# A change to a kernel

A Trainium2 kernel in Tile. Each change is traced through the code before it is run; then its result is given, and at the end why.

## The inputs

From the reference program:

~~~python
D_MODEL = 1024
BATCH = 1
SEQ = 1024
DEPTH = 1
GRID_W = 64
HEAD_DIM = 64
N_Q_HEADS = 8
N_KV_HEADS = 2
GQA_GROUP = N_Q_HEADS // N_KV_HEADS
ATTN_WIDTH = N_Q_HEADS * HEAD_DIM
KV_WIDTH = N_KV_HEADS * HEAD_DIM
Q_BLOCK = 128
AXIAL_DIM = HEAD_DIM // 2
ROPE_THETA = 10000.0
CHUNK = 128
N_GROUPS = 8
GMLP_WIDTH = 512
GROUP_DIM = GMLP_WIDTH // N_GROUPS
N_BRANCHES = 2
EPS = 1e-6
IN_SIZES = (ATTN_WIDTH, KV_WIDTH, KV_WIDTH, ATTN_WIDTH,
            GMLP_WIDTH, GMLP_WIDTH, GMLP_WIDTH, N_BRANCHES * D_MODEL)
IN_WIDTH = sum(IN_SIZES)
IN_SPLITS = tuple(int(s) for s in np.cumsum(IN_SIZES)[:-1])
kernel_name = "hybrid_gqa_axialrope_gmlp_gated_merge"
_drawn_inputs = setup_inputs
def setup_inputs(seed: int = 0) -> dict:
    key = jax.random.key(seed)
    ks = jax.random.split(key, 16)
    L = DEPTH
    nrm = lambda k, shape, fan: jax.random.normal(k, shape, jnp.float32) * (fan ** -0.5)
    return {
        "x": jax.random.normal(ks[0], (BATCH, SEQ, D_MODEL), jnp.float32),
        "norm_gain": 1.0 + 0.05 * jax.random.normal(ks[1], (L, D_MODEL), jnp.float32),
        "w_in": nrm(ks[2], (L, D_MODEL, IN_WIDTH), D_MODEL),
        "q_gain": 1.0 + 0.05 * jax.random.normal(ks[3], (L, HEAD_DIM), jnp.float32),
        "k_gain": 1.0 + 0.05 * jax.random.normal(ks[4], (L, HEAD_DIM), jnp.float32),
        "w_proj_attn": nrm(ks[5], (L, ATTN_WIDTH, D_MODEL), ATTN_WIDTH),
        "ln_v_gain": 1.0 + 0.05 * jax.random.normal(ks[6], (L, GMLP_WIDTH), jnp.float32),
        "ln_v_bias": 0.02 * jax.random.normal(ks[7], (L, GMLP_WIDTH), jnp.float32),
        "w_spatial": nrm(ks[8], (L, N_GROUPS, CHUNK, CHUNK), CHUNK),
        "b_spatial": 1.0 + 0.05 * jax.random.normal(ks[9], (L, N_GROUPS, CHUNK), jnp.float32),
        "w_proj_gmlp": nrm(ks[10], (L, GMLP_WIDTH, D_MODEL), GMLP_WIDTH),
        "b_merge": 0.02 * jax.random.normal(ks[11], (L, N_BRANCHES, D_MODEL), jnp.float32),
        "w_out": nrm(ks[12], (L, D_MODEL, D_MODEL), D_MODEL),
        "final_gain": 1.0 + 0.05 * jax.random.normal(ks[13], (D_MODEL,), jnp.float32),
    }
def setup_inputs(seed=0):
    import zlib
    import numpy as np
    out = dict(_drawn_inputs(seed))
    spreads = {}
    factors = {'q_gain': 8.0,
     'k_gain': 8.0,
     'w_proj_attn': 3.203,
     'ln_v_gain': 5.473,
     'ln_v_bias': 29.435,
     'b_spatial': 5.721,
     'b_merge': 8.0}
    for name, (base, spread) in spreads.items():
        noise = np.random.default_rng([zlib.crc32(name.encode()), seed]).standard_normal(out[name].shape)
        drawn = base * np.exp(spread * noise) if base else spread * noise
        out[name] = __import__('jax').numpy.asarray(drawn.astype(out[name].dtype))
    for name, factor in factors.items():
        out[name] = (out[name] * factor).astype(out[name].dtype)
    return out
~~~

## The kernel

This version passes the check below.

~~~python
import math
from contextlib import ExitStack
import concourse.bass as bass
import concourse.tile as tile
from concourse import mybir
from concourse.masks import make_identity
from concourse._compat import with_exitstack
F32 = mybir.dt.float32
F32R = mybir.dt.float32r
F16 = mybir.dt.float16
AF = mybir.ActivationFunctionType
ALU = mybir.AluOpType
AX = mybir.AxisListType
P = 128
NT = 8
D = 1024
EPS = 1e-6
PSCALE = 32768.0
GELU_C = math.sqrt(2.0 / math.pi)
W_VIN, W_Q, W_KV, W_TR, W_PROJ, W_OUT = 0, 4, 8, 10, 38, 46
C_GAIN, C_BM, C_LNG, C_LNB, C_BSP, C_QG, C_QGS, C_KG, C_KGS, C_COS, C_SIN, C_END = (
    0, 8, 24, 28, 32, 544, 608, 672, 736, 800, 1312, 1824)
@with_exitstack
def hybrid_block_kernel(
    ctx: ExitStack,
    tc: tile.TileContext,
    x: bass.AP,
    xT: bass.AP,
    wall: bass.AP,
    cst: bass.AP,
    fgr: bass.AP,
    wsp: bass.AP,
    out: bass.AP,
):
    nc = tc.nc
    act, dve, pool, pe = nc.scalar, nc.vector, nc.gpsimd, nc.tensor
    sb = ctx.enter_context(tc.tile_pool(name="sb", bufs=1))
    ps = ctx.enter_context(tc.tile_pool(name="ps", bufs=1, space=bass.MemoryType.PSUM))
    BUFS = {"xh": 8, "xl": 8, "T16": 3, "P": 2, "p16": 2, "ptr": 4, "og": 2, "rB": 1}
    def t4(tag, name, dt=F32, shape=(P, 1024)):
        return sb.tile(list(shape), dt, tag=tag, bufs=BUFS[tag], name=name)
    def t2(name, dt=F32):
        return sb.tile([P, 512], dt, tag="t2", bufs=4, name=name)
    def t8(tag, bufs, name, dt=F32R):
        return sb.tile([P, 2, 1024], dt, tag=tag, bufs=bufs, name=name)
    def small(name, n=1):
        return sb.tile([P, n], F32, tag=f"sm{n}", bufs=8 if n == 1 else 3, name=name)
    def const(shape, name, dt=F32):
        return sb.tile(shape, dt, tag=name, bufs=1, name=name)
    def ps_s(name):
        return ps.tile([P, 1024], F32, tag="S", bufs=2, name=name)
    def ps_o(name):
        return ps.tile([P, 512], F32, tag="o", bufs=2, name=name)
    def ps_z(name):
        return ps.tile([P, 512], F32, tag="z", bufs=2, name=name)
    def ps_oz(i, name):
        return (ps_z if i % 2 else ps_o)(name)
    def H(h):
        return slice(512 * h, 512 * h + 512)
    def C(c):
        return slice(128 * c, 128 * c + 128)
    def heads(ap):
        return ap.rearrange("p (h d) -> p h d", d=64)
    mhalf = const([P, 16], "mhalf")
    dve.memset(mhalf, -0.5)
    warm = const([P, 1], "warm")
    act.activation(warm, mhalf[:, 0:1], AF.Exp)
    cs = const([P, C_BSP], "cs")
    gain = cs[:, C_GAIN:C_GAIN + 8]
    ident = t2("ident")[:, 0:P]
    make_identity(nc, ident)
    identr = const([P, P], "identr", F32R)
    dve.tensor_copy(identr, ident)
    ones = t2("ones")[:, 0:P]
    dve.memset(ones, 1.0)
    def hi_part(eng, hi, raw):
        if eng is pool:
            pool.tensor_scalar(out=hi, in0=raw, scalar1=1.0, scalar2=1.0, op0=ALU.mult, op1=ALU.mult)
        elif eng is act:
            act.copy(hi, raw)
        else:
            dve.tensor_copy(hi, raw)
    def split(hi, lo, raw, eng, eng_lo=dve):
        hi_part(eng, hi, raw)
        eng_lo.tensor_tensor(out=lo, in0=raw, in1=hi.bitcast(F32), op=ALU.subtract)
    def load_w(i, half):
        raw = sb.tile([P, 512], F32, tag="wraw", bufs=3, name=f"wraw{i}{half}")
        nc.sync.dma_start(out=raw, in_=wall[i, :, H(half)])
        return raw
    def stream_w(i, half, eng=pool, eng_lo=dve):
        raw = load_w(i, half)
        hi = sb.tile([P, 512], F32R, tag="wh", bufs=3, name=f"wh{i}{half}")
        lo = sb.tile([P, 512], F32R, tag="wl", bufs=3, name=f"wl{i}{half}")
        split(hi, lo, raw, eng, eng_lo)
        return hi, lo
    def power_rstd(dst, ssq, n, inv):
        dve.tensor_scalar(out=dst, in0=ssq, scalar1=inv, scalar2=EPS, op0=ALU.mult, op1=ALU.add)
        pool.tensor_tensor(out=dst, in0=dst, in1=mhalf[:, 0:n], op=ALU.pow)
    xh, xl = [], []
    xsq = t4("rB", "xsq")
    def load_x(dt):
        raw = t4("T16", f"xraw{dt}")
        hi = t4("xh", f"xh{dt}", F32R)
        lo = t4("xl", f"xl{dt}", F32R)
        for r in ([H(0), H(1)] if dt == 0 else [slice(0, 1024)]):
            nc.sync.dma_start(out=raw[:, r], in_=xT[C(dt), r])
        if dt == 0:
            nc.scalar.dma_start(out=cs, in_=cst[:, 0:C_BSP])
        for r in ([H(0), H(1)] if dt == 0 else [slice(0, 1024)]):
            act.activation(hi[:, r], raw[:, r], AF.Copy, scale=gain[:, dt:dt + 1])
            dve.scalar_tensor_tensor(out=lo[:, r], in0=raw[:, r], scalar=gain[:, dt:dt + 1], in1=hi[:, r].bitcast(F32),
                                     op0=ALU.mult, op1=ALU.subtract)
        xh.append(hi)
        xl.append(lo)
        return raw
    def add_square(dt, raw):
        if dt == 0:
            act.activation(xsq, raw, AF.Square)
        else:
            sq = t4("og", f"xsq{dt}")
            act.activation(sq, raw, AF.Square)
            pool.tensor_tensor(out=xsq, in0=xsq, in1=sq, op=ALU.add)
    def mm3(o, ah, al, bh, bl, start, stop):
        pe.matmul(o, ah, bh, start=start, stop=False)
        pe.matmul(o, ah, bl, start=False, stop=False)
        pe.matmul(o, al, bh, start=False, stop=stop)
    kvb = [ps_oz(b, f"kv{b}") for b in range(4)]
    for i in range(4):
        for j in range(2):
            dt = 2 * i + j
            raw = load_x(dt)
            if j == 0:
                wh, wl = stream_w(W_KV + i // 2, i % 2)
            r = slice(256 * j, 256 * j + 256)
            for tt in range(NT):
                o = kvb[tt // 2][:, 256 * (tt % 2):256 * (tt % 2) + 256]
                mm3(o, xh[dt][:, C(tt)], xl[dt][:, C(tt)], wh[:, r], wl[:, r],
                    dt == 0 and tt % 2 == 0, dt == 7 and tt % 2 == 1)
            add_square(dt, raw)
    kn = t4("T16", "kn")
    vn = t4("og", "vn")
    for b in range(4):
        src = kvb[b].rearrange("p (t e) -> p t e", e=256)
        r = slice(256 * b, 256 * b + 256)
        act.copy(kn[:, r].rearrange("p (t e) -> p t e", e=128), src[:, :, 0:128])
        dve.tensor_copy(vn[:, r].rearrange("p (t e) -> p t e", e=128), src[:, :, 128:256])
    def nat_weights(first, dts):
        ws = []
        for dt in dts:
            raw = load_w(first + dt // 2, dt % 2)
            if dt % 2 == 0:
                hi = t4("P" if dt < 4 else "p16", f"nh{first}{dt}", F32R)
                lo = t4("ptr", f"nl{first}{dt}", F32R)
            split(hi[:, H(dt % 2)], lo[:, H(dt % 2)], raw, pool)
            ws.append((hi[:, H(dt % 2)], lo[:, H(dt % 2)]))
        return ws
    def nat_group(name, g, ws):
        sp = ps_s(f"{name}{g}")
        for dt in range(8):
            for k in range(2):
                c = C(2 * g + k)
                mm3(sp[:, H(k)], xh[dt][:, c], xl[dt][:, c], ws[dt][0], ws[dt][1], dt == 0, dt == 7)
        return sp
    wv = nat_weights(W_VIN, range(8))
    ssp = ps_z("ssx")
    for tt in range(NT):
        pe.matmul(ssp[:, 2 * tt:2 * tt + 2], xsq[:, C(tt)], ones[:, 0:2], start=True, stop=True)
    rstd = const([P, NT], "rstd")
    power_rstd(rstd, ssp[:, 0:16].rearrange("p (t k) -> p t k", k=2)[:, :, 0], NT, 1.0 / D)
    bmh = const([P, 16], "bmh")
    dve.tensor_scalar(out=bmh, in0=cs[:, C_BM:C_BM + 16], scalar1=0.5, scalar2=None, op0=ALU.mult)
    rstdh = const([P, NT], "rstdh")
    dve.tensor_scalar(out=rstdh, in0=rstd, scalar1=0.5, scalar2=None, op0=ALU.mult)
    rsq = const([P, NT], "rsq")
    dve.tensor_tensor(out=rsq, in0=rstd, in1=rstd, op=ALU.mult)
    wsh = t4("og", "wsh", F32R)
    wsl = t4("og", "wsl", F32R)
    wsr = []
    for h in range(2):
        raw = sb.tile([P, 512], F32, tag="wraw", bufs=3, name=f"wspr{h}")
        wsr.append(raw)
        nc.sync.dma_start(out=raw, in_=wsp[:, H(h)])
        split(wsh[:, H(h)], wsl[:, H(h)], raw, pool)
    bsp = t2("bsp")
    nc.sync.dma_start(out=bsp, in_=cst[:, C_BSP:C_BSP + 512])
    bterm = const([P, 4, 128], "bterm")
    for h in range(2):
        pt = ps_o(f"wsum{h}")
        pe.matmul(pt, ones, wsr[h], start=True, stop=True)
        for t in (2 * h, 2 * h + 1):
            for g2 in range(2):
                rows = slice(64 * g2, 64 * g2 + 64)
                dve.scalar_tensor_tensor(
                    out=bterm[rows, t, :], in0=pt[rows, C(2 * (t % 2) + g2)], scalar=cs[rows, C_LNB + t:C_LNB + t + 1],
                    in1=bsp[rows, C(t)], op0=ALU.mult, op1=ALU.add)
    rB = t4("rB", "rB")
    for hh in range(2):
        dg = t2(f"dg{hh}")
        for k in range(4):
            tt = 4 * hh + k
            dve.tensor_scalar(out=dg[:, C(k)], in0=identr.bitcast(F32), scalar1=rstdh[:, tt:tt + 1], scalar2=None, op0=ALU.mult)
        pt = ps_oz(hh, f"rb{hh}")
        pe.matmul(pt, ones, dg, start=True, stop=True)
        act.copy(rB[:, H(hh)], pt)
    def gelu_of_half(w, t):
        act.activation(t, w, AF.Square, scale=2.0)
        pool.tensor_scalar(out=t, in0=t, scalar1=0.044715, scalar2=1.0, op0=ALU.mult, op1=ALU.add)
        pool.tensor_tensor(out=t, in0=t, in1=w, op=ALU.mult)
        act.activation(t, t, AF.Tanh, scale=2.0 * GELU_C)
        dve.scalar_tensor_tensor(out=t, in0=t, scalar=1.0, in1=w, op0=ALU.add, op1=ALU.mult)
    def v_post(c, w):
        g = t2(f"vg{c}")
        gelu_of_half(w, g)
        st = small(f"st{c}", 6)
        dve.bn_stats(st, g)
        mv = small(f"mv{c}", 2)
        dve.bn_aggr(mv, st)
        rs = small(f"rs{c}")
        power_rstd(rs, mv[:, 1:2], 1, 1.0)
        dve.tensor_scalar(out=g, in0=g, scalar1=mv[:, 0:1], scalar2=rs, op0=ALU.subtract, op1=ALU.mult)
        vh = sb.tile([P, 512], F32R, tag="wh", bufs=3, name=f"vh{c}")
        vl = sb.tile([P, 512], F32R, tag="wl", bufs=3, name=f"vl{c}")
        split(vh, vl, g, act)
        return vh, vl
    def spatial(c, vhl):
        vh, vl = vhl
        for hp in range(2):
            pt = ps_oz(hp, f"sp{c}{hp}")
            for k in range(2):
                t = 2 * hp + k
                r = slice(256 * t, 256 * t + 256)
                mm3(pt[:, 256 * k:256 * k + 256], vh[:, C(t)], vl[:, C(t)], wsh[:, r], wsl[:, r], True, True)
            p3 = pt.rearrange("p (k i) -> p k i", k=2)
            for g2 in range(2):
                rows = slice(64 * g2, 64 * g2 + 64)
                act.copy(vm[rows, 2 * hp:2 * hp + 2, C(c)], p3[rows, :, C(g2)])
    def head_norm(src, tmp, t0, n, name):
        act.activation(tmp, src, AF.Square)
        f = small(name, 16)
        f3 = f.rearrange("p (t h) -> p t h", t=n)
        bc = [P, n, 16 // n]
        dve.tensor_reduce(out=f, in_=heads(tmp), axis=AX.X, op=ALU.add)
        dve.tensor_tensor(out=f3, in0=f3, in1=rsq[:, t0:t0 + n, None].broadcast_to(bc), op=ALU.mult)
        power_rstd(f, f, 16, 1.0 / 64)
        dve.tensor_tensor(out=f3, in0=f3, in1=rstd[:, t0:t0 + n, None].broadcast_to(bc), op=ALU.mult)
        dve.tensor_tensor(out=heads(src), in0=heads(src), in1=f[:, :, None].broadcast_to([P, 16, 64]), op=ALU.mult)
    def rope(src, tmp, A, B, n, nh):
        for k in range(n if nh > 2 else nh):
            def pick(ap, shared):
                v = ap.rearrange("p (t h a b c) -> p t h a b c", t=n, h=nh, a=2, b=2)
                return v[:, k] if nh > 2 else v[:, :, k]
            s5, t5 = pick(src, False), pick(tmp, False)
            b5 = B.rearrange("p t (a b c) -> p t a b c", a=2, b=2)
            b5 = b5[:, k:k + 1] if nh > 2 else b5
            for b in range(2):
                pool.tensor_tensor(out=t5[:, :, :, b, :], in0=s5[:, :, :, 1 - b, :],
                                   in1=b5[:, :, :, b, :].broadcast_to([P, 8, 2, 16]), op=ALU.mult)
        s4 = src.rearrange("p (t h d) -> p t h d", t=n, h=nh)
        dve.tensor_tensor(out=s4, in0=s4, in1=A[:, :, None, :].broadcast_to([P, n, nh, 64]), op=ALU.mult)
        dve.tensor_tensor(out=src, in0=src, in1=tmp, op=ALU.add)
    def q_post(g, qst):
        tmp = t4("og", f"qtmp{g}")
        head_norm(qst, tmp, 2 * g, 2, f"qf{g}")
        rope(qst, tmp, Aq[:, 2 * g:2 * g + 2], Bq[:, 2 * g:2 * g + 2], 2, 8)
        q4 = qst.rearrange("p (t h d) -> p t h d", h=8, d=64)
        for k in range(2):
            tt = 2 * g + k
            qs = t4("ptr", f"qs{tt}", F32R).rearrange("p (h d) -> p h d", d=128)
            act.copy(qs[:, :, 0:64], q4[:, k])
            dve.tensor_tensor(out=qs[:, :, 64:128], in0=q4[:, k], in1=qs[:, :, 0:64].bitcast(F32), op=ALU.subtract)
            for hh in range(2):
                pt = ps_o(f"qtp{tt}{hh}").bitcast(F32R)
                for h in range(4):
                    pe.transpose(pt[:, C(h)], qs[:, 4 * hh + h, :], identr)
                for i in range(2):
                    act.copy(qT[2 * hh + i][:, :, C(tt)],
                             pt[:, 256 * i:256 * i + 256].bitcast(F32).rearrange("p (h t) -> p h t", t=128))
    vm = sb.tile([P, 4, 1024], F32, tag="vm", bufs=1, name="vm")
    vst = {}
    def v_group(g):
        sp = nat_group("v", g, wv)
        for k in range(2):
            c = 2 * g + k
            if c % 4 == 0:
                vst["t"] = t8("qT", 4, f"vst{c}", F32)
            vst[c] = vst["t"][:, c % 4 // 2, H(c % 2)]
            act.activation(vst[c], sp[:, H(k)], AF.Copy, scale=rstdh[:, c:c + 1])
    def v_finish(g):
        for c in (2 * g, 2 * g + 1):
            spatial(c, v_post(c, vst[c]))
    v_group(0)
    v_group(1)
    v_finish(0)
    ktmp = t4("T16", "ktmp")
    rtk = t8("qT", 4, "rtk", F32)
    tq = t4("T16", "tabq")
    tabq = [tq[:, H(i)] for i in range(2)]
    nc.sync.dma_start(out=rtk[:, 0, :], in_=cst[:, C_COS:C_END])
    gq = t2("gq")
    nc.sync.dma_start(out=gq[:, 0:256], in_=cst[:, C_QG:C_QG + 256])
    dve.tensor_scalar(out=gq[:, 0:128], in0=gq[:, 0:128], scalar1=0.125, scalar2=None, op0=ALU.mult)
    for tab, o in (((rtk[:, 1, H(0)], rtk[:, 1, H(1)]), 128), (tabq, 0)):
        for half in range(2):
            pool.tensor_tensor(
                out=heads(tab[half]), in0=heads(rtk[:, 0, H(half)]),
                in1=gq[:, None, o + 64 * half:o + 64 * half + 64].broadcast_to([P, 8, 64]),
                op=ALU.mult)
    Aq, Bq = (heads(t) for t in tabq)
    Ak, Bk = (heads(rtk[:, 1, H(i)]) for i in range(2))
    vS = sb.tile([P, 8, 2, 128], F32R, tag="vS", bufs=1, name="vS")
    kT = sb.tile([P, 4, 1024], F32R, tag="kT", bufs=1, name="kT")
    v3 = vn.rearrange("p (t e) -> p t e", e=128)
    pool.tensor_tensor(out=v3, in0=v3, in1=rstd[:, :, None].broadcast_to([P, 8, 128]), op=ALU.mult)
    v4 = vn.rearrange("p (t h d) -> p t h d", h=2, d=64)
    act.copy(vS[:, :, :, 0:64], v4)
    dve.tensor_tensor(out=vS[:, :, :, 64:128], in0=v4, in1=vS[:, :, :, 0:64].bitcast(F32), op=ALU.subtract)
    head_norm(kn, ktmp, 0, 8, "kf")
    rope(kn, ktmp, Ak, Bk, 8, 2)
    kr4 = kn.rearrange("p (t v d) -> p t v d", v=2, d=64)
    for tt in range(NT):
        kd = t2(f"kd{tt}", F32R).rearrange("p (v s e d) -> p v s e d", v=2, s=2, e=2)
        pt = ps_oz(tt, f"ktp{tt}").bitcast(F32R)
        for v in range(2):
            src = kr4[:, tt, v, None, :].broadcast_to([P, 2, 64])
            act.copy(kd[:, v, 0], src)
            dve.tensor_tensor(out=kd[:, v, 1], in0=src, in1=kd[:, v, 0].bitcast(F32), op=ALU.subtract)
            for s in range(2):
                pe.transpose(pt[:, C(2 * v + s)], kd[:, v, s].rearrange("p e d -> p (e d)"), identr)
        act.copy(kT[:, :, C(tt)], pt.bitcast(F32).rearrange("p (s k) -> p s k", k=128))
    v_group(2)
    v_finish(1)
    v_group(3)
    v_finish(2)
    wq = nat_weights(W_Q, range(8))
    qsts = {}
    qT = None
    for g in range(4):
        sp = nat_group("q", g, wq)
        if g == 0:
            v_finish(3)
            for t in range(4):
                m3 = vm[:, t, :].rearrange("p (c i) -> p c i", i=128)
                dve.scalar_tensor_tensor(out=m3, in0=m3, scalar=cs[:, C_LNG + t:C_LNG + t + 1],
                                         in1=bterm[:, t:t + 1, :].broadcast_to([P, 8, 128]),
                                         op0=ALU.mult, op1=ALU.add)
        qsts[g] = t4("T16", f"qst{g}")
        act.copy(qsts[g], sp)
        if g == 1:
            qT = [t8("qT", 4, f"qT{j}") for j in range(4)]
        if g:
            q_post(g - 1, qsts[g - 1])
    q_post(3, qsts[3])
    def z_mm(o, ws, h):
        for dt in range(8):
            wh, wl = ws[dt // 4]
            pe.matmul(o, wh[:, C(dt % 4)], xh[dt][:, H(h)], start=(dt == 0), stop=False)
            pe.matmul(o, wh[:, C(dt % 4)], xl[dt][:, H(h)], start=False, stop=False)
            pe.matmul(o, wl[:, C(dt % 4)], xh[dt][:, H(h)], start=False, stop=(dt == 7))
    def silu2(zp, h, name):
        w = t2(f"{name}w")
        dve.tensor_tensor(out=w, in0=zp, in1=rB[:, H(h)], op=ALU.mult)
        t = t2(f"{name}t")
        act.activation(t, w, AF.Tanh)
        dve.scalar_tensor_tensor(out=t, in0=t, scalar=1.0, in1=w, op0=ALU.add, op1=ALU.mult)
        return t
    def fill_u(et, h, ws):
        zp = ps_z(f"u{et}{h}")
        z_mm(zp, ws, h)
        w = t2(f"uw{et}{h}")
        dve.tensor_tensor(out=w, in0=zp, in1=rB[:, H(h)], op=ALU.mult)
        t = t2(f"ut{et}{h}")
        gelu_of_half(w, t)
        pool.tensor_tensor(out=vm[:, et, H(h)], in0=vm[:, et, H(h)], in1=t, op=ALU.mult)
    def fill_b(et, h, ws):
        zp = ps_z(f"gb{et}{h}")
        z_mm(zp, ws, h)
        t = silu2(zp, h, f"gb{et}{h}")
        pool.tensor_tensor(out=vm[:, et, H(h)], in0=vm[:, et, H(h)], in1=t, op=ALU.mult)
    og, gat = {}, {}
    def fill_a(et, h, ws):
        zp = ps_z(f"ga{et}{h}")
        z_mm(zp, ws, h)
        t = silu2(zp, h, f"ga{et}{h}")
        pool.tensor_tensor(out=t, in0=t, in1=og[et][:, H(h)], op=ALU.mult)
        if h == 0:
            gat[et] = t8("qT", 4, f"gat{et}")
        split(gat[et][:, 0, H(h)], gat[et][:, 1, H(h)], t, act)
    T16 = {}
    WENG = (act, pool)
    PLENG = (pool, pool, act, act)
    def scores(j, qt, h):
        sp = ps_s(f"s{j}{qt}{h}")
        v = j // 2
        qs = qT[j][:, h, C(qt)]
        for hf in range(2):
            pe.matmul(sp[:, H(hf)], qs, kT[:, 2 * v, H(hf)], start=True, stop=False)
            pe.matmul(sp[:, H(hf)], qs, kT[:, 2 * v + 1, H(hf)], start=False, stop=True)
        nm = small(f"nm{j}{qt}{h}")
        dve.tensor_reduce(out=nm, in_=sp, axis=AX.X, op=ALU.max, negate=True)
        Pt = t4("P", f"P{j}{qt}{h}")
        rsum = small(f"rsum{j}{qt}{h}")
        act.activation(Pt, sp, AF.Exp, bias=nm, accum_out=rsum)
        ri = small(f"ri{j}{qt}{h}")
        dve.tensor_scalar(out=ri, in0=rsum, scalar1=1.0 / PSCALE, scalar2=None, op0=ALU.mult)
        dve.reciprocal(ri, ri)
        p16 = t4("p16", f"p16{j}{qt}{h}", F16, (P, 2048))
        pool.tensor_scalar(out=p16[:, 0:1024], in0=Pt, scalar1=ri, scalar2=1.0, op0=ALU.mult, op1=ALU.mult)
        dve.scalar_tensor_tensor(out=p16[:, 1024:2048], in0=Pt, scalar=ri, in1=p16[:, 0:1024],
                                 op0=ALU.mult, op1=ALU.subtract)
        T = t4("T16", f"T{j}{qt}{h}", F16, (P, 16, 128))
        nc.sync.dma_start_transpose(T, p16)
        T16[j, qt, h] = T
    def mix(j, qt):
        v = j // 2
        ot = ps_o(f"o{j}{qt}")
        for a in range(2):
            ph = t4("ptr", f"ph{j}{qt}{a}", F32R).rearrange("p (k h q) -> p k h q", h=2, q=128)
            pl = t4("ptr", f"pl{j}{qt}{a}", F32R).rearrange("p (k h q) -> p k h q", h=2, q=128)
            for h in range(2):
                T = T16[j, qt, h]
                act.copy(ph[:, :, h, :], T[:, 4 * a:4 * a + 4, :])
                hi_part(PLENG[2 * a + h], pl[:, :, h, :], T[:, 8 + 4 * a:12 + 4 * a, :])
            for k in range(4):
                kt = 4 * a + k
                for p, last in ((ph, False), (pl, kt == 7)):
                    pe.matmul(ot[:, 0:256], vS[:, kt, v, :], p[:, k].rearrange("p h q -> p (h q)"),
                              start=(kt == 0 and p is ph), stop=last)
        o2 = sb.tile([64, 256], F32, tag="o2", bufs=1, name=f"o2{j}{qt}")
        act.activation(o2, ot[64:128, 0:256], AF.Copy, scale=1.0 / PSCALE)
        if qt == 0:
            og[j] = t4("og", f"og{j}")
        for h in range(2):
            dve.scalar_tensor_tensor(out=og[j][64 * h:64 * h + 64, C(qt)], in0=ot[0:64, C(h)], scalar=1.0 / PSCALE,
                                     in1=o2[:, C(h)], op0=ALU.mult, op1=ALU.add)
    order = ["u0", "b0", "u1", "a0", "b1", "u2", "a1", "b2", "u3", "a2", "b3", "a3"]
    halves = [(o[0], int(o[1]), h) for o in order for h in range(2)]
    ramp = 3
    steps = len(halves) - ramp
    plan = {}
    last = 0
    for i, (k, et, h) in enumerate(halves[ramp:]):
        last = max(last, i * 32 // steps, 8 * et + 4 * h + 3 if k == "a" else 0)
        plan.setdefault(31 if i == steps - 1 else last, []).append((k, et, h))
    hs = [(j, qt, h) for j in range(4) for qt in range(NT) for h in range(2)]
    ws = {}
    base = {"a": 0, "u": 4, "b": 8}
    fill = {"a": fill_a, "u": fill_u, "b": fill_b}
    def run_fill(k, et, h):
        if h == 0:
            ws[k, et] = [stream_w(W_TR + base[k] + et, i, *WENG) for i in range(2)]
        fill[k](et, h, ws[k, et])
    ahead = 4
    for n in range(ahead):
        scores(*hs[n])
    for f in halves[:ramp]:
        run_fill(*f)
    for n in range(32):
        for m in (2 * n + ahead, 2 * n + ahead + 1):
            if m < 64:
                scores(*hs[m])
        mix(*hs[2 * n][:2])
        for f in plan.get(n, []):
            run_fill(*f)
    gmh = sb.tile([P, 4, 1024], F32R, tag="kT", bufs=1, name="gmh")
    gml = []
    for et in range(4):
        lo = t4("ptr", f"gml{et}", F32R)
        split(gmh[:, et, :], lo, vm[:, et, :], pool)
        gml.append(lo)
    y_hi = sb.tile([P, 4, 1024], F32, tag="vm", bufs=1, name="y47")
    ys = []
    for dt in range(8):
        gates = []
        for b in range(2):
            ws = [stream_w(W_TR + 12 + 8 * b + dt, i) for i in range(2)]
            zp = ps_s(f"g{b}{dt}")
            t = t4("T16", f"gg{b}{dt}")
            for h in range(2):
                z_mm(zp[:, H(h)], ws, h)
                dve.tensor_tensor(out=t[:, H(h)], in0=zp[:, H(h)], in1=rB[:, H(h)], op=ALU.mult)
            act.activation(t, t, AF.Tanh, bias=bmh[:, 8 * b + dt:8 * b + dt + 1])
            gates.append(t)
        y = t4(("P", "p16")[dt // 2], f"y{dt}") if dt < 4 else y_hi[:, dt - 4, :]
        for b in range(2):
            wh, wl = stream_w(W_PROJ + dt, b)
            yp = ps_s(f"y{b}{dt}")
            for h in range(2):
                for et in range(4):
                    if b == 0:
                        gh, gl = gat[et][:, 0, H(h)], gat[et][:, 1, H(h)]
                    else:
                        gh, gl = gmh[:, et, H(h)], gml[et][:, H(h)]
                    c = C(et)
                    pe.matmul(yp[:, H(h)], wh[:, c], gh, start=(et == 0), stop=False)
                    pe.matmul(yp[:, H(h)], wh[:, c], gl, start=False, stop=False)
                    pe.matmul(yp[:, H(h)], wl[:, c], gh, start=False, stop=(et == 3))
            dst = gates[1] if b else y
            for h in range(2):
                dve.scalar_tensor_tensor(out=dst[:, H(h)], in0=gates[b][:, H(h)], scalar=1.0, in1=yp[:, H(h)],
                                         op0=ALU.add, op1=ALU.mult)
        pool.tensor_tensor(out=y, in0=y, in1=gates[1], op=ALU.add)
        ys.append(y)
    yh, yl = [], []
    for dt in range(8):
        hi = t4("xh", f"yh{dt}", F32R)
        lo = t4("xl", f"yl{dt}", F32R)
        split(hi, lo, ys[dt], act)
        yh.append(hi)
        yl.append(lo)
    fg = t4("rB", "fg")
    nc.sync.dma_start(out=fg, in_=fgr)
    wo = []
    def load_wo(dt):
        if dt == 0:
            t = t8("vS", 1, "wo0")
            hl = t[:, 0, :], t[:, 1, :]
        elif dt == 1:
            hl = t4("og", "wo1h", F32R), t4("og", "wo1l", F32R)
        elif dt < 6:
            t = t8("qT", 4, f"wo{dt}")
            hl = t[:, 0, :], t[:, 1, :]
        else:
            if dt == 6:
                load_wo.t = sb.tile([P, 4, 1024], F32R, tag="kT", bufs=1, name="wo67")
            hl = load_wo.t[:, 2 * dt - 12, :], load_wo.t[:, 2 * dt - 11, :]
        for h in range(2):
            split(hl[0][:, H(h)], hl[1][:, H(h)], load_w(W_OUT + dt, h), pool)
        wo.append(hl)
    def out_mm(o, dt, tt, h):
        mm3(o, yh[dt][:, C(tt)], yl[dt][:, C(tt)], wo[dt][0][:, H(h)], wo[dt][1][:, H(h)], dt == 0, dt == 7)
    x_hi = [None]
    def finish(tt, halves):
        if tt < 4:
            xn = t4(("P", "p16")[tt // 2], f"xr{tt}")
        else:
            if tt == 4:
                x_hi[0] = sb.tile([P, 4, 1024], F32, tag="vm", bufs=1, name="xr47")
            xn = x_hi[0][:, tt - 4, :]
        nc.sync.dma_start(out=xn, in_=x[C(tt), :])
        for h in range(2):
            dve.scalar_tensor_tensor(out=xn[:, H(h)], in0=halves[h], scalar=0.5, in1=xn[:, H(h)],
                                     op0=ALU.mult, op1=ALU.add)
        sq = t4("T16", f"sq{tt}")
        ss = small(f"ss{tt}")
        act.activation(sq, xn, AF.Square, accum_out=ss)
        power_rstd(ss, ss, 1, 1.0 / D)
        dve.scalar_tensor_tensor(out=xn, in0=xn, scalar=ss, in1=fg, op0=ALU.mult, op1=ALU.mult)
        nc.sync.dma_start(out=out[C(tt), :], in_=xn)
    sps = [ps_s(f"wos{i}") for i in range(2)]
    banks = [s[:, H(h)] for s in sps for h in range(2)] + [ps_oz(i, f"wo{i}") for i in range(4)]
    for dt in range(8):
        load_wo(dt)
        for tt in range(4):
            for h in range(2):
                out_mm(banks[2 * tt + h], dt, tt, h)
    for tt in range(4):
        finish(tt, [banks[2 * tt], banks[2 * tt + 1]])
    for tt in range(4, 8):
        sp = ps_s(f"wo{tt}")
        for h in range(2):
            for dt in range(8):
                out_mm(sp[:, H(h)], dt, tt, h)
        finish(tt, [sp[:, H(0)], sp[:, H(1)]])
def _layout(a):
    import numpy as np
    f = np.float32
    x = a["x"][0]
    w = a["w_in"][0]
    def nat(cols, per):
        m = w[:, cols].reshape(8 // per, per, 128, -1).transpose(0, 2, 1, 3)
        return m.reshape(8 // per, 128, 1024)
    tr = np.concatenate([w[:, 768:1792], w[:, 2304:4864]], axis=1)
    tr = tr.reshape(8, 128, 28, 128).transpose(2, 1, 0, 3).reshape(28, 128, 1024)
    pj = np.stack([a["w_proj_attn"][0], a["w_proj_gmlp"][0]])
    pj = pj.reshape(2, 4, 128, 8, 128).transpose(3, 2, 0, 1, 4).reshape(8, 128, 1024)
    wall = np.concatenate([nat(slice(1792, 2304), 2), nat(slice(0, 512), 2), nat(slice(512, 768), 4),
                           tr, pj, a["w_out"][0].reshape(8, 128, 1024)])
    t = np.arange(1024)
    inv = f(10000.0) ** (-np.arange(0, 32, 2, dtype=f) / f(32))
    ra = (t // 64).astype(f)[:, None] * inv
    ca = (t % 64).astype(f)[:, None] * inv
    cos = np.concatenate([np.cos(ra), np.cos(ra), np.cos(ca), np.cos(ca)], axis=1)
    sin = np.concatenate([-np.sin(ra), np.sin(ra), -np.sin(ca), np.sin(ca)], axis=1)
    cos, sin = (m.astype(f).reshape(8, 128, 64).transpose(1, 0, 2).reshape(128, 512) for m in (cos, sin))
    def swap(g):
        return g.reshape(2, 2, 16)[:, ::-1].reshape(64)
    def rep(v):
        return np.broadcast_to(v, (128,) + v.shape).reshape(128, -1)
    qg, kg = a["q_gain"][0], a["k_gain"][0]
    bs = np.repeat(a["b_spatial"][0].reshape(4, 2, 128), 64, axis=1).transpose(1, 0, 2).reshape(128, 512)
    cst = np.concatenate([
        a["norm_gain"][0].reshape(8, 128).T, a["b_merge"][0].reshape(16, 128).T,
        a["ln_v_gain"][0].reshape(4, 128).T, a["ln_v_bias"][0].reshape(4, 128).T, bs,
        rep(qg), rep(swap(qg)), rep(kg), rep(swap(kg)), cos, sin], axis=1)
    wsp = a["w_spatial"][0].transpose(2, 0, 1).reshape(128, 1024)
    arrays = [x, x.T, wall, cst, rep(a["final_gain"]), wsp]
    return [np.ascontiguousarray(v) for v in arrays]
_NAMES = ["x", "xT", "wall", "cst", "fgr", "wsp"]
def kernel(**inputs):
    import numpy as _np
    import concourse.bacc as _bacc
    import concourse.tile as _tile
    from concourse import mybir as _mybir
    from concourse.bass_utils import run_bass_kernel_spmd as _run
    ins = {k: _np.asarray(v) for k, v in inputs.items()}
    nc = _bacc.Bacc("TRN2", target_bir_lowering=False, num_devices=1, dynamic_dma_scratch_size=1024)
    arrays, args = {}, []
    for name, a in zip(_NAMES, _layout(ins)):
        arrays[f"in_{name}_dram"] = a
        args.append(nc.dram_tensor(f"in_{name}_dram", a.shape, _mybir.dt.from_np(a.dtype), kind="ExternalInput").ap())
    args.append(nc.dram_tensor("out_0_dram", (1024, 1024), _mybir.dt.float32, kind="ExternalOutput").ap())
    with _tile.TileContext(nc, schedule_with_timeline_sim=True) as tc:
        hybrid_block_kernel(tc, *args)
    r = _run(nc, [arrays], core_ids=[0])
    return r.results[0]["out_0_dram"].reshape(1, 1024, 1024)
~~~

## The check

Each version is built for the chip and then run in the instruction-level simulator with its race detector on. The run must end, and the outputs must be finite and agree with the reference within bounds. A version can fail by a data race, a semaphore race, a deadlock, NaN or inf, wrong values, a read of memory that it has not written, or a refusal by the build. The simulator fills memory that was never written with NaN and refuses most reads of bytes that still belong to an earlier tile. Tile gives a tile its slot at its first write; tiles of one tag take their slots in the order in which the code first writes them, while other ready work may be reordered; a deadlock over slots is found when the kernel is built.

## Change 1, to the kernel above

~~~diff
--- before.py
+++ after.py
@@ -16,6 +16,7 @@
 D = 1024
 EPS = 1e-6
 PSCALE = 32768.0
+VSCALE = 16384.0
 GELU_C = math.sqrt(2.0 / math.pi)
 W_VIN, W_Q, W_KV, W_TR, W_PROJ, W_OUT = 0, 4, 8, 10, 38, 46
 C_GAIN, C_BM, C_LNG, C_LNB, C_BSP, C_QG, C_QGS, C_KG, C_KGS, C_COS, C_SIN, C_END = (
@@ -36,7 +37,7 @@
     act, dve, pool, pe = nc.scalar, nc.vector, nc.gpsimd, nc.tensor
     sb = ctx.enter_context(tc.tile_pool(name="sb", bufs=1))
     ps = ctx.enter_context(tc.tile_pool(name="ps", bufs=1, space=bass.MemoryType.PSUM))
-    BUFS = {"xh": 8, "xl": 8, "T16": 3, "P": 2, "p16": 2, "ptr": 4, "og": 2, "rB": 1}
+    BUFS = {"xh": 8, "xl": 8, "T16": 4, "vS": 1, "P": 2, "p16": 2, "og": 2, "rB": 1}
     def t4(tag, name, dt=F32, shape=(P, 1024)):
         return sb.tile(list(shape), dt, tag=tag, bufs=BUFS[tag], name=name)
     def t2(name, dt=F32):
@@ -150,9 +151,11 @@
             raw = load_w(first + dt // 2, dt % 2)
             if dt % 2 == 0:
                 hi = t4("P" if dt < 4 else "p16", f"nh{first}{dt}", F32R)
-                lo = t4("ptr", f"nl{first}{dt}", F32R)
-            split(hi[:, H(dt % 2)], lo[:, H(dt % 2)], raw, pool)
-            ws.append((hi[:, H(dt % 2)], lo[:, H(dt % 2)]))
+            if dt % 4 == 0:
+                lo = t8("ptr", 2, f"nl{first}{dt}")
+            l = lo[:, dt % 4 // 2, H(dt % 2)]
+            split(hi[:, H(dt % 2)], l, raw, pool)
+            ws.append((hi[:, H(dt % 2)], l))
         return ws
     def nat_group(name, g, ws):
         sp = ps_s(f"{name}{g}")
@@ -265,7 +268,9 @@
         q4 = qst.rearrange("p (t h d) -> p t h d", h=8, d=64)
         for k in range(2):
             tt = 2 * g + k
-            qs = t4("ptr", f"qs{tt}", F32R).rearrange("p (h d) -> p h d", d=128)
+            if k == 0:
+                qs2 = t8("ptr", 2, f"qs{g}")
+            qs = qs2[:, k, :].rearrange("p (h d) -> p h d", d=128)
             act.copy(qs[:, :, 0:64], q4[:, k])
             dve.tensor_tensor(out=qs[:, :, 64:128], in0=q4[:, k], in1=qs[:, :, 0:64].bitcast(F32), op=ALU.subtract)
             for hh in range(2):
@@ -307,13 +312,35 @@
                 op=ALU.mult)
     Aq, Bq = (heads(t) for t in tabq)
     Ak, Bk = (heads(rtk[:, 1, H(i)]) for i in range(2))
-    vS = sb.tile([P, 8, 2, 128], F32R, tag="vS", bufs=1, name="vS")
+    vS = sb.tile([P, 8, 2, 128], F16, tag="vS", bufs=1, name="vS")
     kT = sb.tile([P, 4, 1024], F32R, tag="kT", bufs=1, name="kT")
     v3 = vn.rearrange("p (t e) -> p t e", e=128)
     pool.tensor_tensor(out=v3, in0=v3, in1=rstd[:, :, None].broadcast_to([P, 8, 128]), op=ALU.mult)
+    vscr = t2("vscr")
+    vab, dgv, vinv = (vscr[:, C(i)] for i in range(3))
+    e2 = vscr[:, 384:448]
+    dve.tensor_reduce(out=vab, in_=vn.rearrange("p (t e) -> p e t", e=128), axis=AX.X, op=ALU.max,
+                      apply_absolute_value=True)
+    vmx = small("vmx")
+    pt = ps_o("vabT")
+    pe.transpose(pt[:, 0:P], vab, identr.bitcast(F32))
+    dve.tensor_reduce(out=vmx, in_=pt[:, 0:P], axis=AX.X, op=ALU.max)
+    dve.tensor_scalar(out=vmx, in0=vmx, scalar1=1e-30, scalar2=None, op0=ALU.max)
+    dve.tensor_scalar(out=dgv, in0=identr.bitcast(F32), scalar1=vmx, scalar2=None, op0=ALU.mult)
+    pt = ps_z("vmxB")
+    pe.matmul(pt[:, 0:P], ones, dgv, start=True, stop=True)
+    dve.reciprocal(vinv, pt[:, 0:P])
+    dve.tensor_tensor(out=e2, in0=identr[:, 0:64].bitcast(F32), in1=identr[:, 64:128].bitcast(F32), op=ALU.add)
+    dve.tensor_tensor(out=vab.rearrange("p (v d) -> p v d", v=2), in0=pt[:, 0:P].rearrange("p (v d) -> p v d", v=2),
+                      in1=e2[:, None, :].broadcast_to([P, 2, 64]), op=ALU.mult)
+    vsc = const([P, 2], "vsc")
+    dve.tensor_reduce(out=vsc, in_=vab.rearrange("p (v d) -> p v d", v=2), axis=AX.X, op=ALU.add)
+    dve.tensor_scalar(out=vsc, in0=vsc, scalar1=1.0 / (PSCALE * VSCALE), scalar2=None, op0=ALU.mult)
+    pool.tensor_tensor(out=v3, in0=v3, in1=vinv[:, None, :].broadcast_to([P, 8, 128]), op=ALU.mult)
     v4 = vn.rearrange("p (t h d) -> p t h d", h=2, d=64)
-    act.copy(vS[:, :, :, 0:64], v4)
-    dve.tensor_tensor(out=vS[:, :, :, 64:128], in0=v4, in1=vS[:, :, :, 0:64].bitcast(F32), op=ALU.subtract)
+    act.activation(vS[:, :, :, 0:64], v4, AF.Copy, scale=VSCALE)
+    dve.scalar_tensor_tensor(out=vS[:, :, :, 64:128], in0=v4, scalar=VSCALE, in1=vS[:, :, :, 0:64],
+                             op0=ALU.mult, op1=ALU.subtract)
     head_norm(kn, ktmp, 0, 8, "kf")
     rope(kn, ktmp, Ak, Bk, 8, 2)
     kr4 = kn.rearrange("p (t v d) -> p t v d", v=2, d=64)
@@ -381,13 +408,13 @@
         zp = ps_z(f"ga{et}{h}")
         z_mm(zp, ws, h)
         t = silu2(zp, h, f"ga{et}{h}")
-        pool.tensor_tensor(out=t, in0=t, in1=og[et][:, H(h)], op=ALU.mult)
+        dve.scalar_tensor_tensor(out=t, in0=t, scalar=vsc[:, et // 2:et // 2 + 1], in1=og[et][:, H(h)],
+                                 op0=ALU.mult, op1=ALU.mult)
         if h == 0:
             gat[et] = t8("qT", 4, f"gat{et}")
         split(gat[et][:, 0, H(h)], gat[et][:, 1, H(h)], t, act)
     T16 = {}
     WENG = (act, pool)
-    PLENG = (pool, pool, act, act)
     def scores(j, qt, h):
         sp = ps_s(f"s{j}{qt}{h}")
         v = j // 2
@@ -407,31 +434,23 @@
         pool.tensor_scalar(out=p16[:, 0:1024], in0=Pt, scalar1=ri, scalar2=1.0, op0=ALU.mult, op1=ALU.mult)
         dve.scalar_tensor_tensor(out=p16[:, 1024:2048], in0=Pt, scalar=ri, in1=p16[:, 0:1024],
                                  op0=ALU.mult, op1=ALU.subtract)
-        T = t4("T16", f"T{j}{qt}{h}", F16, (P, 16, 128))
-        nc.sync.dma_start_transpose(T, p16)
-        T16[j, qt, h] = T
+        if h == 0:
+            T16[j, qt] = sb.tile([P, 2, 16, 128], F16, tag="ptr", bufs=2, name=f"T{j}{qt}")
+        nc.sync.dma_start_transpose(T16[j, qt][:, h], p16)
     def mix(j, qt):
         v = j // 2
         ot = ps_o(f"o{j}{qt}")
-        for a in range(2):
-            ph = t4("ptr", f"ph{j}{qt}{a}", F32R).rearrange("p (k h q) -> p k h q", h=2, q=128)
-            pl = t4("ptr", f"pl{j}{qt}{a}", F32R).rearrange("p (k h q) -> p k h q", h=2, q=128)
-            for h in range(2):
-                T = T16[j, qt, h]
-                act.copy(ph[:, :, h, :], T[:, 4 * a:4 * a + 4, :])
-                hi_part(PLENG[2 * a + h], pl[:, :, h, :], T[:, 8 + 4 * a:12 + 4 * a, :])
-            for k in range(4):
-                kt = 4 * a + k
-                for p, last in ((ph, False), (pl, kt == 7)):
-                    pe.matmul(ot[:, 0:256], vS[:, kt, v, :], p[:, k].rearrange("p h q -> p (h q)"),
-                              start=(kt == 0 and p is ph), stop=last)
+        T = T16[j, qt]
+        for kt in range(8):
+            for p in range(2):
+                pe.matmul(ot[:, 0:256], vS[:, kt, v, :], T[:, :, 8 * p + kt, :],
+                          start=(kt == 0 and p == 0), stop=(kt == 7 and p == 1))
         o2 = sb.tile([64, 256], F32, tag="o2", bufs=1, name=f"o2{j}{qt}")
-        act.activation(o2, ot[64:128, 0:256], AF.Copy, scale=1.0 / PSCALE)
+        act.copy(o2, ot[64:128, 0:256])
         if qt == 0:
             og[j] = t4("og", f"og{j}")
         for h in range(2):
-            dve.scalar_tensor_tensor(out=og[j][64 * h:64 * h + 64, C(qt)], in0=ot[0:64, C(h)], scalar=1.0 / PSCALE,
-                                     in1=o2[:, C(h)], op0=ALU.mult, op1=ALU.add)
+            dve.tensor_tensor(out=og[j][64 * h:64 * h + 64, C(qt)], in0=ot[0:64, C(h)], in1=o2[:, C(h)], op=ALU.add)
     order = ["u0", "b0", "u1", "a0", "b1", "u2", "a1", "b2", "u3", "a2", "b3", "a3"]
     halves = [(o[0], int(o[1]), h) for o in order for h in range(2)]
     ramp = 3
@@ -464,9 +483,10 @@
     gmh = sb.tile([P, 4, 1024], F32R, tag="kT", bufs=1, name="gmh")
     gml = []
     for et in range(4):
-        lo = t4("ptr", f"gml{et}", F32R)
-        split(gmh[:, et, :], lo, vm[:, et, :], pool)
-        gml.append(lo)
+        if et % 2 == 0:
+            lo = t8("ptr", 2, f"gml{et}")
+        split(gmh[:, et, :], lo[:, et % 2, :], vm[:, et, :], pool)
+        gml.append(lo[:, et % 2, :])
     y_hi = sb.tile([P, 4, 1024], F32, tag="vm", bufs=1, name="y47")
     ys = []
     for dt in range(8):
@@ -512,8 +532,7 @@
     wo = []
     def load_wo(dt):
         if dt == 0:
-            t = t8("vS", 1, "wo0")
-            hl = t[:, 0, :], t[:, 1, :]
+            hl = t4("vS", "wo0h", F32R), t4("T16", "wo0l", F32R)
         elif dt == 1:
             hl = t4("og", "wo1h", F32R), t4("og", "wo1l", F32R)
         elif dt < 6:
~~~

### Trace

1. The diff, hunk by hunk.
 - `VSCALE = 16384.0` is new.
 - `BUFS`: `T16` 3 to 4, `vS` 1 added, `ptr` removed (now requested through `t8` or `sb.tile`, 2 slots).
 - `nat_weights`: low parts go into two `ptr` tiles of [P,2,1024].
 - `q_post`: one `ptr` tile per group, `qs2[:, k, :]`.
 - `vS` becomes F16. A new block normalises `vn` per column, using `vscr` (tag `t2`), `vmx` (`sm1`), `vabT` (PSUM tag `o`), `vmxB` (PSUM tag `z`) and the constant `vsc`.
 - `fill_a`: the Pool multiply becomes a Vector op that also applies `vsc`.
 - `scores`: the transposed tile is [P,2,16,128] F16 in `ptr`, one per (j, qt).
 - `mix`: no copies into `ph` and `pl`; 16 F16 matmuls straight from `T`; no `1.0 / PSCALE`.
 - `gml`: two `ptr` tiles hold four low parts.
 - `load_wo(0)`: `vS` slot plus a `T16` slot.

2. Space. `ptr` was 4 × 4096 = 16384 bytes per partition and is now 2 × 8192. `T16` grows by 4096. `vS` was 8·2·128·4 = 8192 and is now 4096; `wo0h` at 4096 fits it. The net change is `vsc` alone. PSUM stays at 2·2 + 2 + 2 = 8 banks.

3. `nat_weights`: dt = 0 allocates `lo` with halves at indices 0 and 0, dt 2 and 3 use index 1, and dt 4 takes the second tile. The `l` appended each time is that trip's slice. `q_post`: `qs2` is set at k = 0 and used at k = 1. Both close.

4. `ones` is now read later. `ones = t2("ones")` holds a `t2` slot, and `pe.matmul(pt[:, 0:P], ones, dgv, ...)` extends its life beyond `vg0`, `vg1` and `gq`. Does `vg0` need that slot? Not if slots come from a free pool. The passing code shows that they do: `tq` (T16) lives until `q_post(3)`, while `qst2`, three allocations after it with three slots, must be written before that. So `ones` only reduces `t2` to three free slots; `vg1`, `gq` and `vscr` can coexist. Closed.

5. Arithmetic of the new block. `vab` is the column maximum of |v| per partition. The transpose into `vabT` and the max along the free dimension give the maximum per column on partition e. `dgv` is its diagonal, and `ones` times it broadcasts the maxima to all partitions. `e2[p, d]` is 1 where p mod 64 = d, so `vsc[p, v]` is the maximum of column 64v + (p mod 64), divided by PSCALE·VSCALE. `og` rows are 64h + d, and `et // 2` is the kv head, matching `v = j // 2`. Values of at most 16384 and 32768 fit F16, and sums accumulate in fp32. The scale is right.

6. `mix`: `T[:, :, 8 * p + kt, :]` is [P,2,128], 256 columns for the 256 of `ot`. `start` holds only at kt 0, p 0. Both operands are F16. Closed.

7. `ptr` in the loop: four scores fill two tiles. Score m = 4 needs a slot that `mix(0, 0)` frees, and that mix reads only the first tile, which is already written in full. Closed.

8. Slots of the new block before it runs: which tiles does `vn` share a tag with? `vn = t4("og", "vn")`, then `wsh = t4("og", "wsh", F32R)` and `wsl = t4("og", "wsl", F32R)`, with `"og": 2`. In first-write order these are `vn`, `wsh`, `wsl`. The two slots go to `vn` and `wsh`, so `wsl` cannot be first written until `vn` is released (`wsh` lives until the last `spatial`).

9. In the version before the change, `vn` was retired by the Pool multiply by `rstd`, `act.copy(vS...)` and one subtract. None of these needs `wsl` or a contested tag, and the scheduler may move them ahead of the waiting `spatial` work. That is how three `og` tiles passed with two slots.

10. What retires `vn` now? Its last readers are `act.activation(vS[:, :, :, 0:64], v4, ...)` and the `scalar_tensor_tensor` after it. They follow `v3 *= vinv`, `vinv` comes from `vmxB`, `vmxB` from `dgv`, `dgv` from `vmx`, and `vmx` from `vabT`. So `vn` is released only after `vabT` (tag `o`) and `vmxB` (tag `z`) have slots.

11. Order of tag `o` up to there: `kv0`, `kv2`, `wsum0`, `wsum1`, `rb0`, then `spatial(0)` gives `sp00`, `spatial(1)` gives `sp10`, then `vabT`. Both spatial tiles come from `v_finish(0)`, which stands earlier in the code, so both must be first written before `vabT`.

12. Can `sp00` be written without `wsl`? `mm3(pt[...], vh, vl, wsh, wsl, True, True)` starts with `pe.matmul(o, ah, bh, ...)`, that is `vh` by `wsh`. That needs no `wsl`, so `sp00` may take one `o` slot, and likewise `sp10` the other. The next matmul in each, `pe.matmul(o, ah, bl, ...)`, reads `wsl`. Neither tile is released before its copies into `vm`, which follow those matmuls.

13. Therefore `o` has two slots, held by `sp00` and `sp10`, both waiting for `wsl`. `wsl` waits for `vn`'s slot, `vn` waits for `vabT`, and `vabT` waits for an `o` slot. Tag `z` repeats this with `sp01`, `sp11` and `vmxB`. The cycle is closed.

14. Can reordering escape? Moving `vabT` ahead of `sp00` would break first-write order in tag `o`. Freeing the other `og` slot needs `wsh` released, whose readers include `spatial(7)`. Taking `wsl` before `vn` is barred the same way. No schedule opens the cycle.

15. Remaining places. `wo0l` holds one `T16` slot to the end, leaving three for the `sq` tiles. `gml` slices are distinct. `fill_a` reads `vsc` after its writes in code order, with dependencies tracked by Tile. No other fault was found.

16. Weighing. The arithmetic and the space hold. The slot cycle `wsl` → `vn` → `vabT` → `sp00`/`sp10` → `wsl` holds on every schedule and is met while the kernel is built, before any value exists. The forecast is a deadlock over slots.

Verdict before the run: it deadlocks (chance of passing: 4 in 100).

### Result

The version deadlocked.

~~~text
DeadlockException: Deadlock detected!
Tile wsl_437 (needed by I-441, InstTensorTensor from kernel.py::86) is waiting for a slot of tag 'og' of pool 'sb' (bufs=2); all of that tag's slots are held by vn_371, wsh_436.
Tile fg_5902 (needed by I-5903, InstDMACopy from kernel.py::531) is waiting for a slot of tag 'rB' of pool 'sb' (bufs=1); all of that tag's slots are held by rB_461.
Tile vabT_671 (needed by I-672, InstMatmult from kernel.py::326) is waiting for a slot of tag 'o' of pool 'ps' (bufs=2); all of that tag's slots are held by sp00_600, sp10_636.
Tile kd2_723 (needed by I-725, InstTensorCopy from kernel.py::352) is waiting for a slot of tag 't2' of pool 'sb' (bufs=4); all of that tag's slots are held by kd0_701, kd1_712, ones_73, vscr_668.
Tile wraw141_1626 (needed by I-1627, InstDMACopy from kernel.py::89) is waiting for a slot of tag 'wraw' of pool 'sb' (bufs=3); all of that tag's slots are held by wraw140_1620, wspr0_438, wspr1_442.
Tile qst2_1353 (needed by I-1354, InstTensorCopy from kernel.py::374) is waiting for a slot of tag 'T16' of pool 'sb' (bufs=4); all of that tag's slots are held by kn_370, qst0_1199, qst1_1250, tabq_656.
If the tiles on a line above must be live at the same time, raise bufs= for their tag or give some of them another tag.
  line 631, in kernel: with _tile.TileContext(nc, schedule_with_timeline_sim=True) as tc:
~~~

## Trying a fix

Step 13 found this cycle: `wsl_437` waits on `vn_371` and `wsh_436` in `og`, while `vabT_671` waits on `sp00_600` and `sp10_636` in `o`. Step 13's `z` twin, `vmxB`, needs the same cure: both PSUM tiles need a tag whose earlier tiles retire without `wsl`, as `S` does.

~~~diff
--- before.py
+++ after.py
@@ -323,10 +323,10 @@
                       apply_absolute_value=True)
     vmx = small("vmx")
-    pt = ps_o("vabT")
+    pt = ps_s("vabT")
     pe.transpose(pt[:, 0:P], vab, identr.bitcast(F32))
     dve.tensor_reduce(out=vmx, in_=pt[:, 0:P], axis=AX.X, op=ALU.max)
     dve.tensor_scalar(out=vmx, in0=vmx, scalar1=1e-30, scalar2=None, op0=ALU.max)
     dve.tensor_scalar(out=dgv, in0=identr.bitcast(F32), scalar1=vmx, scalar2=None, op0=ALU.mult)
-    pt = ps_z("vmxB")
+    pt = ps_s("vmxB")
     pe.matmul(pt[:, 0:P], ones, dgv, start=True, stop=True)
     dve.reciprocal(vinv, pt[:, 0:P])
~~~

In `S` the earlier tiles are `v0` and `v1`, retired by their copies into `vst`, which need no `wsl`. Then `vabT` and `vmxB` run, `vn` retires, `wsl` gets its slot and the spatial tiles finish. PSUM stays at eight banks, and `v2` follows once `vabT` is read. The remaining risk is a hidden later fault in the F16 mix or the regrouped `ptr` slots; their counts and scales recount cleanly, so a pass is likely. Chance of passing: 87 in 100.

The patched version passed the check.

The pass confirms that the ring is open and that no later fault stops the simulated run; the patched version was not run on a chip. The patch cures the fault for the check and keeps the whole change. `v_group(2)` now waits for slots of `S` behind `vabT` and `vmxB`. Placing the `rstd` multiply and the normalising block before `v_finish(0)` would also put both PSUM tiles ahead of the spatial tiles in `o` and `z`; that was not tried. The two changed lines were tested only together.

## Why change 1 failed

The rule is that tiles of one tag are first written in the code's order, so a ring closes when every slot of a tag is held by tiles whose release depends on a tile that queues behind them for a slot of that tag. The order is the stated check's; the shared tags are the code's. Before the change `vn` could retire through the `rstd` multiply, one copy and one subtract, none of which needs a PSUM slot behind `spatial`.

On a chip. The build stops while the instructions are being ordered, so no program exists and nothing reaches a chip.

The trace in hindsight. Steps 8 to 13 decided it and hold: the shared `og` slots, the new chain that keeps `vn` live, and the spatial tiles ahead in `o`. The result also supports step 4, since `vscr_668` did get a `t2` slot beside `ones_73`. The repeat on tag `z` in step 13 fits the code, but the message has no line for it, and no run left `vmxB` in `z` with `vabT` moved. The arithmetic of steps 5 and 6 had no run in the failing version; the patched version keeps those lines and passed.

To carry over. When a change puts a step that needs a slot, in SBUF or in PSUM, between a tile and its last reader, check whether that tag's earlier tiles wait for a tile queued behind the first one's own slot. Sharing that worked because the tile retired independently may then close into a ring.
